# A change to a kernel

A Trainium2 kernel in raw Bass. Each change is traced through the code before it is run; then its result is given, and at the end why.

## The inputs

From the reference program:

~~~python
D_MODEL = 1024
BATCH = 1
SEQ = 1024
DEPTH = 1
GLA_HEADS = 4
GLA_DK = 64
GLA_DV = 128
GLA_RANK = 16
GLA_TAU = 16.0
GLA_CHUNK = 16
DIFF_HEADS = 4
DIFF_DH = 64
DIFF_DV = 2 * DIFF_DH
Q_BLOCK = 128
ALIBI_MAX_BIAS = 8.0
D_FF = 2816
EPS = 1e-6
N_BRANCH = 2
N_MOD = 9
GLA_KW = GLA_HEADS * GLA_DK
GLA_VW = GLA_HEADS * GLA_DV
DIFF_QW = DIFF_HEADS * 2 * DIFF_DH
DIFF_VW = DIFF_HEADS * DIFF_DV
IN_SIZES = (GLA_KW, GLA_KW, GLA_VW, GLA_VW, GLA_RANK, DIFF_QW, DIFF_QW, DIFF_VW, N_BRANCH * D_MODEL)
IN_COLS = GLA_KW * 2 + GLA_VW * 2 + GLA_RANK + DIFF_QW * 2 + DIFF_VW + N_BRANCH * D_MODEL
kernel_name = "hybrid_gla_diffattn_macaron_adaln"
_drawn_inputs = setup_inputs
def setup_inputs(seed: int = 0) -> dict:
    key = jax.random.key(seed)
    ks = jax.random.split(key, 24)
    L, D = DEPTH, D_MODEL
    nrm = jax.random.normal
    def gain(k, n):
        return 1.0 + 0.02 * nrm(k, (L, n), jnp.float32)
    return {
        "x": nrm(ks[0], (BATCH, SEQ, D), jnp.float32),
        "c": nrm(ks[1], (BATCH, D), jnp.float32),
        "w_ada": nrm(ks[2], (L, D, N_MOD * D), jnp.float32) * (0.5 * D ** -0.5),
        "b_ada": 0.02 * nrm(ks[3], (L, N_MOD * D), jnp.float32),
        "ffn1_norm": gain(ks[4], D),
        "ffn1_w_in": nrm(ks[5], (L, D, 2 * D_FF), jnp.float32) * D ** -0.5,
        "ffn1_w_out": nrm(ks[6], (L, D_FF, D), jnp.float32) * D_FF ** -0.5,
        "mix_norm": gain(ks[7], D),
        "w_in": nrm(ks[8], (L, D, IN_COLS), jnp.float32) * D ** -0.5,
        "gla_alpha_w2": nrm(ks[9], (L, GLA_RANK, GLA_KW), jnp.float32) * GLA_RANK ** -0.5,
        "gla_alpha_b": 0.1 * nrm(ks[10], (L, GLA_KW), jnp.float32),
        "gla_head_norm": gain(ks[11], GLA_DV),
        "diff_lq1": 0.1 * nrm(ks[12], (L, DIFF_DH), jnp.float32),
        "diff_lk1": 0.1 * nrm(ks[13], (L, DIFF_DH), jnp.float32),
        "diff_lq2": 0.1 * nrm(ks[14], (L, DIFF_DH), jnp.float32),
        "diff_lk2": 0.1 * nrm(ks[15], (L, DIFF_DH), jnp.float32),
        "diff_head_norm": gain(ks[16], DIFF_DV),
        "w_branch_a": nrm(ks[17], (L, GLA_VW, D), jnp.float32) * GLA_VW ** -0.5,
        "w_branch_b": nrm(ks[18], (L, DIFF_VW, D), jnp.float32) * DIFF_VW ** -0.5,
        "w_out": nrm(ks[19], (L, D, D), jnp.float32) * D ** -0.5,
        "ffn2_norm": gain(ks[20], D),
        "ffn2_w_in": nrm(ks[21], (L, D, 2 * D_FF), jnp.float32) * D ** -0.5,
        "ffn2_w_out": nrm(ks[22], (L, D_FF, D), jnp.float32) * D_FF ** -0.5,
        "final_norm": 1.0 + 0.02 * nrm(ks[23], (D,), jnp.float32),
    }
def setup_inputs(seed=0):
    import zlib
    import numpy as np
    out = dict(_drawn_inputs(seed))
    spreads = {}
    factors = {'b_ada': 2.951,
     'ffn1_norm': 8.0,
     'mix_norm': 8.0,
     'gla_alpha_b': 8.0,
     'gla_head_norm': 23.342,
     'diff_lq1': 7.387,
     'diff_lk1': 3.125,
     'diff_lq2': 64.0,
     'diff_lk2': 6.233,
     'diff_head_norm': 64.0,
     'ffn2_norm': 30.442,
     'final_norm': 8.42}
    for name, (base, spread) in spreads.items():
        noise = np.random.default_rng([zlib.crc32(name.encode()), seed]).standard_normal(out[name].shape)
        drawn = base * np.exp(spread * noise) if base else spread * noise
        out[name] = __import__('jax').numpy.asarray(drawn.astype(out[name].dtype))
    for name, factor in factors.items():
        out[name] = (out[name] * factor).astype(out[name].dtype)
    return out
~~~

## The kernel

This version passes the check below. Parts that the changes do not touch are left out, as marked.

~~~python
import numpy as np
import concourse.bass as bass
from concourse import mybir
from contextlib import ExitStack
F32 = mybir.dt.float32
F32R = mybir.dt.float32r
I32 = mybir.dt.int32
ALU = mybir.AluOpType
ACT = mybir.ActivationFunctionType
AX = mybir.AxisListType
P = 128
D = 1024
S = 1024
KT = D // P
TT = S // P
HALF = S // 2
# ... lines 17 to 39 left out
EC = (LEVELS + 2) * P
# ... lines 41 to 63 left out
def build_program(nc, a, out):
    ctx = ExitStack()
    with ctx:
        def sb(name, shape, dt=F32):
            return ctx.enter_context(nc.sbuf_tensor(name, shape, dt))
        def sem(name):
            return ctx.enter_context(nc.semaphore(name))
# ... lines 71 to 91 left out
        def at(st_, name, shape, dt=F32):
            return st_.enter_context(nc.sbuf_tensor(name, shape, dt))
# ... lines 94 to 102 left out
        with stage() as st_:
            at(st_, "pad_un", [P, (FRONT + 32 * 1024) // 4])
            unf = at(st_, "unf", [P, 4, 4, HALF])
            at(st_, "pad_t4", [P, (48 + 8) * 1024 // 4])
            t4_raw = at(st_, "t4_raw", [P, 4, HALF])
# ... lines 108 to 137 left out
        def un_place(n, hf, k):
            if n == 1:
                return un_b[piece(n, hf, k) % 4]
            return unf[:, hf + 2 * (k // 4), k % 4, :]
# ... lines 142 to 146 left out
        def u_place(n, hf, k):
            if n == 1:
                return u_hi[:, hf, k, :], u_lo[:, hf, k, :]
            hi, lo = block_of(hf, k // 4)
            return hi[:, k % 4, :], lo[:, k % 4, :]
        B00, B10, B11, T4 = block_of(0, 0), block_of(0, 1), block_of(1, 1), (t4[:, 0], t4[:, 1])
        T3, T2, T1 = (t32[:, 0], t32[:, 1]), (t32[:, 2], t32[:, 3]), (t1[:, 0], t1[:, 1])
# ... lines 154 to 184 left out
        mx = sm("mx", [P, 2, 2, 2])
        nmx = sm("nmx", [P, 2, 2])
        lsum = sm("lsum", [P, 2, 2])
        rec = sm("rec", [P, 2, 2])
        ratio = sm("ratio", [P, 2])
        y_hi = [rar[:, j * S:(j + 1) * S] for j in (0, 6, 1, 4)]
        y_lo = [rar[:, j * S:(j + 1) * S] for j in (2, 7, 3, 5)]
        z = [far[:, j * S:(j + 1) * S] for j in (6, 7, 5, 8, 0, 1, 2, 3)]
        sig_b = [far[:, 4 * S + j * HALF:4 * S + (j + 1) * HALF] for j in range(2)]
        h_dram = nc.dram_tensor("h_dram", (P, KT * S), F32).ap()
        ps = [ctx.enter_context(nc.psum_tensor(f"ps{i}", [P, HALF], F32)) for i in range(8)]
        def fm(name):
            return vecT[:, ROWS[name][0]:ROWS[name][1]]
        vec_in = sem("vec_in")
        const_ready = sem("const_ready")
        vec_t = sem("vec_t")
        vecT_ready = sem("vecT_ready")
        c_ready = sem("c_ready")
        x_in = [sem(f"x_in{j}") for j in range(TT)]
        x_t = sem("x_t")
        h_act = sem("h_act")
        ada_in = [sem(f"ada_in{j}") for j in range(KT)]
        ada_used = sem("ada_used")
        half_in = [sem(f"half_in{j}") for j in range(2)]
        half_used = sem("half_used")
        dsh_ready = sem("dsh_ready")
        gate_ready = sem("gate_ready")
        hs_high = sem("hs_high")
        hs_ready = sem("hs_ready")
        hs_used = sem("hs_used")
        combined = sem("combined")
        classic_done = sem("classic_done")
# ... lines 217 to 226 stand in the diff
        w_in_sem = [sem(f"w_loaded{j}") for j in range(SLOTS)]
        w_go = sem("w_go")
        w_high = sem("w_high")
        w_split = sem("w_split")
        unit_done = sem("unit_done")
        sq_ready = sem("sq_ready")
        sq_used = sem("sq_used")
        ln_ready = sem("ln_ready")
        rstd_ready = sem("rstd_ready")
        un_ready = sem("un_ready")
        uhi_ready = sem("uhi_ready")
        un2_ready = sem("un2_ready")
        ulo_dve = sem("ulo_dve")
        ulo_pool = sem("ulo_pool")
        ms_done = sem("ms_done")
        out_half = sem("out_half")
        silu_ready = sem("silu_ready")
        prod_ready = sem("prod_ready")
        hhi_ready = sem("hhi_ready")
        hlo_ready = sem("hlo_ready")
        out_done = sem("out_done")
        acc_done = sem("acc_done")
        y_ready = sem("y_ready")
        low_init = sem("low_init")
        w2_in = sem("w2_in")
        lam_in = sem("lam_in")
        spill = sem("spill")
        low_ready = sem("low_ready")
        z_done = sem("z_done")
        abs_ready = sem("abs_ready")
        ez_ready = sem("ez_ready")
        lz_ready = sem("lz_ready")
# ... lines 259 to 388 left out
        def sq_count(n, hf, k):
            return n * 2 * KT + SQUARES[n].index((hf, k)) + 1
        def add_count(n, hf, k):
            return n * 2 * (KT - 1) + [t for t in SQUARES[n] if t[1] > 0].index((hf, k)) + 1
        def half_added(n, hf):
            return add_count(n, hf, KT - 1)
        def piece(n, hf, k):
            return (2 * n + hf) * KT + k
# ... lines 397 to 407 left out
            return x.rearrange("p (j two r) -> p j two r", two=2, r=P >> (l + 1))[:, :, 1, :]
        def blocks(x, l):
            return x.rearrange("p (j r) -> p j r", r=P >> (l + 1))
        POOL_LEVELS = 6
        def k_products(eng, t, c, levels):
            for l in levels:
                e = first_halves(ed[c][:, l * P:(l + 1) * P], l)
                mult = eng.tensor_tensor(e, e, first_halves(gk[c][:, tile(t)], l), ALU.mult)
            return mult
        def sum_cols(m):
            if isinstance(m, int) and m < 3:
                return (ps[7][:, 0:KT], ps[6][:, KT:2 * KT], ps[0][:, 0:KT])[m]
            return ps[7][:, 0:KT]
        def group_hs(f, g):
            return f * FFN_HS + 8 + 18 * (g - 1)
        def second_hs(f, g):
            return group_hs(f, g) + 11
        def down_hs(f, g):
            return group_hs(f, g + 1) + (0 if isinstance(g, int) and g == GROUPS - 1 else 7)
        def step(f, t, what):
            return STEPS * (f * (FT - CLASSIC) + t - CLASSIC) + what
        def hs_cols(n):
            return slice(n % 2 * HALF, (n % 2 + 1) * HALF)
        def raw_loads(f, r):
            return f * (FFN_LOADS + MIX_LOADS) + r // SLOTS + 1
        def mix_loads(u):
            return FFN_LOADS + u // SLOTS + 1
        def ffn_place(g, i, last):
            if last:
                return i // KT, i % KT
            return i // 4 % 2, 4 * (i // 8) + i % 4
        def outs_before(f, g):
            return f * (14 * (GROUPS - 1) + 15) + 14 * g
# ... lines 441 to 449 stand in the diff
            return {"T1": unf[:, 0, i], "T3": unf[:, 1, i], "T2": unf[:, 3, i], "T4": t4_raw[:, i]}[what]
        def t_place(what, i):
            hi, lo = {"T1": T1, "T2": T2, "T3": T3, "T4": T4}[what]
            return hi[:, i, :], lo[:, i, :]
        @block.sync
        def _(sp):
            def columns(u, w, c):
                if u < SLOTS:
                    sp.wait_ge(hs_ready, (188, 191, 192)[u])
                else:
                    sp.wait_ge(w_split, u - SLOTS + 1)
                sp.dma_start(w_raw[:, u % SLOTS, :].rearrange("p (k m) -> p k m", k=KT),
                             w[:, c].rearrange("(k p) m -> p k m", p=P)).then_inc(w_in_sem[u % SLOTS], 16)
            def ffn_columns(f, slot, c, freed):
                if freed is not None:
                    sp.wait_ge(hs_ready, freed)
                sp.dma_start(w_raw[:, slot, :].rearrange("p (k m) -> p k m", k=KT),
                             W_IN[f][:, c].rearrange("(k p) m -> p k m", p=P)).then_inc(w_in_sem[slot], 16)
            def gate_col(f, slot, t, freed):
                ffn_columns(f, slot, bass.ds(t * P, P), freed)
            def up_col(f, slot, t, freed):
                ffn_columns(f, slot, bass.ds(D_FF + t * P, P), freed)
            def out_rows(f, slot, t, freed):
                sp.wait_ge(hs_ready, freed)
                sp.dma_start(w_raw[:, slot, :], W_OUT[f][bass.ds(t * P, P), :]).then_inc(w_in_sem[slot], 16)
            def ada_whole(m, k):
                if m > 0:
                    sp.wait_ge(ada_used, KT * (m - 1) + k + 1)
                sp.dma_start(ada_full[:, k, :], a["w_ada"][0][k * P:(k + 1) * P, m * D:(m + 1) * D]
                             ).then_inc(ada_in[k], 16)
            def ada_piece(m, q):
                i = 2 * KT * (m - 3) + q
# ... lines 482 to 486 left out
            def ffn(f):
# ... lines 488 to 506 left out
                def body(g, m=None, more=True):
                    b = group_hs(f, g)
                    out_rows(f, 1, 2 * g - 1, b + 6)
                    gate_col(f, 2, 2 * g + 1, b + 7)
                    if m is not None:
                        ada_piece(m, 2)
                        ada_piece(m, 3)
                    up_col(f, 0, 2 * g + 1, b + 10)
                    if m is not None:
                        ada_piece(m, 4)
                    if more:
                        gate_col(f, 1, 2 * g + 2, b + 11)
                    else:
                        out_rows(f, 1, 2 * g, b + 11)
                    if m is not None:
                        for q in range(5, 12):
                            ada_piece(m, q)
                    if more:
                        up_col(f, 2, 2 * g + 2, b + 17)
                        out_rows(f, 0, 2 * g, b + 18)
                    else:
                        out_rows(f, 2, 2 * g + 1, b + 17)
                    if m is not None:
                        for q in range(12, 2 * KT):
                            ada_piece(m, q)
                        if not (isinstance(m, int) and m == N_MOD - 1):
                            ada_piece(m + 1, 0)
                            ada_piece(m + 1, 1)
                first = 1
                if f == 0:
                    first = N_MOD - 2
                    with sp.Fori(1, first - 1) as g:
                        body(g, g + 2)
                    body(first - 1, N_MOD - 1)
                with sp.Fori(first, GROUPS - 1) as g:
                    body(g)
                body(GROUPS - 1, more=False)
# ... lines 544 to 593 left out
        def _(pool):
# ... lines 595 to 628 left out
            def split_unit(u):
# ... lines 630 to 638 left out
                nc.gpsimd.tensor_tensor(w_lo[:, slot, :], w_raw[:, slot, :], w_hi[:, slot, :].bitcast(F32),
                                        ALU.subtract).then_inc(w_split, 1)
# ... lines 641 to 643 left out
            def classic_unit(f, c):
# ... lines 645 to 653 left out
                nc.gpsimd.tensor_tensor(w_lo[:, slot, :], w_raw[:, slot, :], w_hi[:, slot, :].bitcast(F32),
                                        ALU.subtract).then_inc(hs_ready, 2)
            def split_hs(n, ring, src):
                pool.wait_ge(hs_used, n - HS_SLOTS + 1)
                pool.sem_inc(w_go, 1)
                hi, lo = w_hi[:, ring // 2, hs_cols(ring)], w_lo[:, ring // 2, hs_cols(ring)]
                nc.gpsimd.tensor_scalar(hi, src, 1.0, 0.0, ALU.mult, ALU.add).then_inc(hs_high, 1)
                pool.wait_ge(hs_high, n + 1)
                nc.gpsimd.tensor_tensor(lo, src, hi.bitcast(F32), ALU.subtract).then_inc(hs_ready, 1)
            def adds(n, first=0, last=2 * KT):
                for hf, k in SQUARES[n][first:last]:
                    if k == 0:
                        continue
                    pool.wait_ge(sq_ready, sq_count(n, hf, k))
                    c = add_count(n, hf, k)
                    if k >= 2:
                        pool.wait_ge(sq_used, add_count(n, hf, k - 1))
                    nc.gpsimd.tensor_tensor(rstd[n][hf], rstd[n][hf], sq_b[n][c % 2], ALU.add).then_inc(sq_used, 1)
            def lows(n, hf, ks):
                for k in ks:
                    j = piece(n, hf, k)
                    hi, lo = u_place(n, hf, k)
                    pool.wait_ge(un2_ready, j // 2 + 1)
                    nc.gpsimd.tensor_tensor(lo, un_place(n, hf, k), hi.bitcast(F32), ALU.subtract).then_inc(ulo_pool, 1)
            def norm(n):
                if n == 0:
                    adds(n)
                    classic_unit(0, 0)
                    classic_unit(0, 1)
                    lows(n, 0, (1, 3, 5, 7))
                elif n == 1:
                    straight(0, 1)
                    adds(n)
                    lows(n, 0, (1, 3))
                    straight(1, 1)
                    lows(n, 0, (5, 7))
                else:
                    adds(n, 0, 14)
                    classic_unit(1, 0)
                    lows(n, 0, (1, 3))
                    adds(n, 14, 15)
                    lows(n, 0, (5,))
                    adds(n, 15)
                    lows(n, 0, (7,))
                    classic_unit(1, 1)
                lows(n, 1, (1, 3, 5, 7))
                if n == 1:
# ... lines 701 to 724 stand in the diff
                u0, u1 = [w_raw[:, up, j * HALF:(j + 1) * HALF] for j in range(2)]
                c = 4 * (f * (FT - CLASSIC) + t - CLASSIC)
                pool.wait_ge(w_in_sem[gate], 16 * loads[0])
                pool.wait_ge(w_in_sem[up], 16 * loads[1])
                split_hs(n, ring % HS_SLOTS, u0)
                nc.gpsimd.tensor_tensor(s1_raw[:], g0, g1, ALU.add).then_inc(combined, 1)
                nc.gpsimd.tensor_tensor(g0, u0, g0, ALU.subtract).then_inc(combined, 1)
                pool.wait_ge(combined, c + 2)
                nc.gpsimd.tensor_tensor(u0, s1_raw[:], u0, ALU.subtract).then_inc(combined, 1)
                pool.wait_ge(combined, c + 3)
                split_hs(n + 1, (ring + 1) % HS_SLOTS, u0)
                if midway is not None:
                    midway()
                split_hs(n + 2, (ring + 2) % HS_SLOTS, g0)
                split_hs(n + 3, (ring + 3) % HS_SLOTS, s1_raw[:])
                split_hs(n + 4, (ring + 4) % HS_SLOTS, u1)
                split_hs(n + 5, (ring + 5) % HS_SLOTS, g1)
                nc.gpsimd.tensor_tensor(u1, u1, u0, ALU.subtract).then_inc(combined, 1)
                pool.wait_ge(combined, c + 4)
                split_hs(n + 6, (ring + 6) % HS_SLOTS, u1)
            def out_tiles(n, ring, raw, loads):
                for j in range(2):
                    pool.wait_ge(w_in_sem[raw[j]], 16 * loads[j])
                for i in range(4):
# ... lines 749 to 767 stand in the diff
                out_tiles((f + 1) * FFN_HS - 4, 2, (1, 2), (l0, l0))
            norm(0)
            ffn(0)
            pool.wait_ge(mod_ready, N_MOD)
            nc.gpsimd.memset(low, 1.0).then_inc(low_init, 1)
            norm(1)
            straight(3, U_HEAD + SLOTS - 3)
            for t in range(TT):
                if t == 0:
                    pool.wait_ge(gqk_act, 4)
                    pool.wait_ge(gqk_dve, 4)
                for c in range(CT):
                    pool.wait_ge(piece_used, piece_at["E", t, c, 2] + 1)
                    k_products(pool, t, c, range(POOL_LEVELS)).then_inc(mult_pool, 1)
            pool.wait_ge(o_done, TT)
            nc.gpsimd.iota(bias_b, [[-1, S]], base=S - P, channel_multiplier=1,
                           allow_small_or_imprecise_dtypes=True).then_inc(bias_ready, 1)
            pool.wait_ge(bias_ready, 1)
            nc.gpsimd.tensor_scalar(bias_b, bias_b, -DIFF_DH ** 0.5 * 2.0 ** (-ALIBI / DIFF_H), 0.0, ALU.mult,
                                    ALU.add).then_inc(bias_ready, 1)
            pool.wait_ge(bias_ready, 2)
            nc.gpsimd.affine_select(out=bias_b, in_=bias_b, compare_op=ALU.is_ge, fill=-2e36, base=S - P,
                                    pattern=[[-1, S]], channel_multiplier=1).then_inc(bias_ready, 1)
            straight(U_HEAD + SLOTS, MIX_UNITS - U_HEAD - SLOTS)
            norm(2)
            ffn(1)
            adds(3)
        @block.scalar
        def _(act):
            def h_final(n, hf, k):
                if n == 0:
                    act.wait_ge(h_act, 8 * hf + 8)
# ... lines 800 to 806 left out
                    out_ = rstd[n][hf]
                    if k > 0:
                        c = add_count(n, hf, k)
                        if c > 2:
                            act.wait_ge(sq_used, c - 2)
                        out_ = sq_b[n][c % 2]
                    nc.scalar.activation(out_, h[:, k, half(hf)], ACT.Square).then_inc(sq_ready, 1)
            def root(n, hf):
                act.wait_ge(ms_done, 2 * n + hf + 1)
                nc.scalar.activation(rstd[n][hf], ps[2 + hf][:], ACT.Ln, bias=eps_c[:, 0:1],
                                     scale=1.0 / D).then_inc(ln_ready, 1)
                act.wait_ge(ln_ready, 2 * n + hf + 1)
                nc.scalar.activation(rstd[n][hf], rstd[n][hf], ACT.Exp, scale=-0.5).then_inc(rstd_ready, 1)
            def first_root(n, first=0):
                squares(n, first, FIRST_RSTD[n])
                root(n, 0)
                if n != 2:
                    squares(n, FIRST_RSTD[n], 2 * KT)
            def norm(n):
                for hf, k in by_half:
                    if n == 1 and (hf, k) == (0, 4):
                        root(n, 1)
                    if n == 2 and (hf, k) == (0, 4):
                        squares(n, 14, 15)
                    if n == 2 and (hf, k) == (1, 0):
                        squares(n, 15, 16)
                        root(n, 1)
                    j = piece(n, hf, k)
                    sh = mod[:, 3 * n * KT + k:3 * n * KT + k + 1]
                    act.wait_ge(un_ready, j + 1)
                    un = un_place(n, hf, k)
                    nc.scalar.activation(u_place(n, hf, k)[0], un, ACT.Identity, bias=sh).then_inc(uhi_ready, 1)
                    if k % 2:
# ... lines 840 to 849 stand in the diff
            def classic_silu(f, t, hf):
                if (t, hf) in ((0, 0), (1, 1)):
                    act.wait_ge(classic_done, 4 * f + 2 * t + 1)
                else:
                    act.wait_ge(hs_used, f * FFN_HS + 4 * t + 2)
                nc.scalar.activation((g0_b, g1_b)[hf], ps[4 - 4 * t + hf][:], ACT.Silu).then_inc(silu_ready, 1)
            def classic(f):
                def t_highs(what):
                    for i in range(4):
                        t_high(f, what, i)
                t_highs("T2")
                classic_silu(f, 0, 0)
                classic_silu(f, 0, 1)
                t_highs("T1")
                for hf in range(2):
                    act.wait_ge(prod_ready, 4 * f + hf + 1)
                    high(f, 0, 0, hf)
                t_highs("T3")
                act.wait_ge(hlo_ready, 2 * FT * f + 2)
                classic_silu(f, 1, 1)
# ... lines 870 to 877 stand in the diff
            def fast_tile(f, t, jj, n, freed):
                if not (isinstance(t, int) and t == CLASSIC):
                    act.wait_ge(tile_step, step(f, t - 1, PROD1))
                act.wait_ge(hs_used, n + 1)
                nc.scalar.activation(u2_b, ps[0][:], ACT.Copy).then_inc(p1_kept, 1)
                for hf, what in ((1, C11), (0, C10)):
                    act.wait_ge(tile_step, step(f, t, what))
                    g = (g0_b, g1_b)[hf]
                    nc.scalar.activation(g, g, ACT.Silu).then_inc(silu_ready, 1)
                act.wait_ge(hs_used, freed)
                for hf, what in ((0, PROD0), (1, PROD1)):
                    act.wait_ge(tile_step, step(f, t, what))
                    high(f, t, jj, hf)
            def ffn(f):
                classic(f)
                def body(g):
                    b = group_hs(f, g)
                    fast_tile(f, 2 * g, 0, b, b + 11)
                    fast_tile(f, 2 * g + 1, 1, b + 11, b + 11)
                body(1)
                with act.Fori(2, GROUPS) as g:
                    body(g)
            def copy(out_, in_, done, scale=1.0):
                nc.scalar.activation(out_, in_, ACT.Copy, scale=scale).then_inc(done, 1)
            def mixer():
                act.wait_ge(low_init, 1)
                act.wait_ge(unit_done, MB + U_GA + 1)
                for hf in range(2):
                    copy(low[0:GLA_RANK, half(hf)], ps[hf][0:GLA_RANK, :], low_ready)
                for b in range(4):
                    act.wait_ge(z_done, b + 1)
                    nc.scalar.activation(la_b[b], ps[4 + b][:], ACT.Abs).then_inc(abs_ready, 1)
                for b in range(4):
# ... lines 911 to 934 left out
                def decays(t, c):
                    for p in range(3):
                        n = piece_at["E", t, c, p]
                        act.wait_ge(piece_ready, n + 1)
                        lo, hi = p * HALF, min((p + 1) * HALF, EC)
                        e = nc.scalar.activation(ed[c][:, lo:hi], ps[4 + n % 2][:, 0:hi - lo], ACT.Exp)
# ... lines 941 to 1085 left out
                for br in range(2):
# ... lines 1087 to 1091 left out
                    for m in range(KT):
# ... lines 1093 to 1098 left out
                        for hf in range(2):
                            n = 2 * KT * br + 2 * m + hf
                            if early:
# ... lines 1102 to 1104 left out
                                continue
# ... lines 1106 to 1144 left out
        def _(dve):
# ... lines 1146 to 1159 left out
            def chunk_out(m):
                if isinstance(m, int) and m < 3:
                    dve.wait_ge(ada_used, KT * (m + 1))
# ... lines 1163 to 1177 left out
                                               mod[:, 5 * KT + m:5 * KT + m + 1], h[:, m, half(hf)],
                                               ALU.mult, ALU.add).then_inc(res_ready, 1)
            def norm(n):
                dve.wait_ge(scale_ready, n + 1)
                for i in range(2 * KT + 1):
                    if n == 2 and i in (4, 8):
                        out_residual(KT - 2 if i == 4 else KT - 1, 1)
                    if i < 2 * KT:
                        hf, k = by_half[i]
                        j = piece(n, hf, k)
                        if k == 0:
                            dve.wait_ge(rstd_ready, 2 * n + hf + 1)
                        if n == 1 and j >= 4:
                            dve.wait_ge(ulo_pool if k % 2 else ulo_dve, j // 2 - 1)
                        nc.vector.scalar_tensor_tensor(un_place(n, hf, k), h[:, k, half(hf)], scale_c[:, n, k:k + 1],
                                                       rstd[n][hf], ALU.mult, ALU.mult).then_inc(un_ready, 1)
                    if i >= 1:
                        hf, k = by_half[i - 1]
                        if k % 2 == 0:
                            j = piece(n, hf, k)
                            dve.wait_ge(uhi_ready, j + 1)
                            hi, lo = u_place(n, hf, k)
                            nc.vector.scalar_tensor_tensor(lo, un_place(n, hf, k),
                                                           mod[:, 3 * n * KT + k:3 * n * KT + k + 1],
                                                           hi.bitcast(F32), ALU.add, ALU.subtract).then_inc(ulo_dve, 1)
            def t_low(q, what, i):
                hi, lo = t_place(what, i)
                dve.wait_ge(thi_ready, thi_index(q, what, i))
                nc.vector.tensor_tensor(lo, t_raw_place(what, i), hi.bitcast(F32), ALU.subtract).then_inc(tlo_dve, 1)
            def token_sums(q):
                sh = 6 * q * KT + 4
                nc.vector.tensor_tensor(dsh[:, q, :], mod[:, sh:sh + 4], mod[:, sh - 4:sh], ALU.subtract).then_inc(dsh_ready, 1)
# ... lines 1210 to 1217 stand in the diff
                                                   ALU.subtract).then_inc(t_dve, 1)
                    dve.wait_ge(t_dve, t_index(q, "T1", i))
                    nc.vector.scalar_tensor_tensor(u11, u11, shift, u00, ALU.add, ALU.subtract).then_inc(t_dve, 1)
                    dve.wait_ge(t_dve, t_index(q, "T2", i))
# ... lines 1222 to 1228 stand in the diff
                nc.vector.tensor_tensor(hid_lo[:, jj, half(hf)], (g0_b, g1_b)[hf],
                                        hid_hi[:, jj, half(hf)].bitcast(F32), ALU.subtract).then_inc(hlo_ready, 1)
            def classic_prod(f, t, hf):
                dve.wait_ge(silu_ready, 2 * FT * f + 2 * t + (hf if t == 0 else 1 - hf) + 1)
                if (t, hf) in ((0, 0), (1, 1)):
                    dve.wait_ge(classic_done, 4 * f + 2 * t + 2)
                else:
                    dve.wait_ge(hs_used, f * FFN_HS + 4 * t + 4)
                g = (g0_b, g1_b)[hf]
                nc.vector.tensor_tensor(g, g, ps[4 - 4 * t + 2 + hf][:], ALU.mult).then_inc(prod_ready, 1)
            def classic(f):
                t_lows(f, "T2")
                classic_prod(f, 0, 0)
                classic_prod(f, 0, 1)
                t_lows(f, "T1")
                low(f, 0, 0, 0)
                low(f, 0, 0, 1)
                t_lows(f, "T3")
                classic_prod(f, 1, 1)
                t_lows(f, "T4")
                classic_prod(f, 1, 0)
                low(f, 1, 1, 0)
                low(f, 1, 1, 1)
            def fast_tile(f, t, n, piece_of, m=None):
                k = f * (FT - CLASSIC) + t - CLASSIC
                s_ = 2 * (f * FT + t)
                dve.wait_ge(p1_kept, k + 1)
                dve.wait_ge(hs_used, n + 2)
                nc.vector.tensor_tensor(u2_b, u2_b, ps[1][:], ALU.add).then_inc(tile_step, 1)
                piece_of()
                dve.wait_ge(tile_step, step(f, t, U2))
                dve.wait_ge(hs_used, n + 3)
                nc.vector.tensor_tensor(u3_b, u2_b, ps[3][:], ALU.add).then_inc(tile_step, 1)
# ... lines 1262 to 1288 left out
            def ffn(f):
# ... lines 1290 to 1295 left out
                token_sums(f)
                classic(f)
                def body(g, sums=False, m=None):
                    left = iter(range(2 * KT if m is not None else 0))
                    def piece_of():
                        q = next(left, None)
                        if q is not None:
                            ada_piece(m, q)
                    b = group_hs(f, g)
                    fast_tile(f, 2 * g, b, piece_of, g + 1 if sums else None)
                    residual(f, g - 1, False, piece_of)
                    for hf in range(2):
                        low(f, 2 * g, 0, hf)
                    fast_tile(f, 2 * g + 1, b + 11, piece_of)
                    for hf in range(2):
                        low(f, 2 * g + 1, 1, hf)
                    for q in range(2 * KT):
                        piece_of()
                first = 2
                if f == 0:
                    body(1, False, 3)
                    first = N_MOD - 2
                    with dve.Fori(2, first) as g:
                        body(g, True, g + 2)
                    body(first, True)
                    first += 1
                else:
                    body(1)
                with dve.Fori(first, GROUPS) as g:
                    body(g)
# ... lines 1326 to 1330 left out
            def low_part(out_, x, hi, done):
                nc.vector.tensor_tensor(out_, x, hi.bitcast(F32), ALU.subtract).then_inc(done, 1)
            def low_scaled(out_, x, scale, hi, done):
                nc.vector.scalar_tensor_tensor(out_, x, scale, hi.bitcast(F32), ALU.mult, ALU.subtract).then_inc(done, 1)
            def mixer():
                for b in range(4):
                    dve.wait_ge(lz_ready, b + 1)
                    nc.vector.scalar_tensor_tensor(la_b[b], ps[4 + b][:], 0.0, la_b[b], ALU.min,
                                                   ALU.subtract).then_inc(la_ready, 1)
# ... lines 1340 to 1407 left out
                for t in range(TT):
# ... lines 1409 to 1418 left out
                    if t % 2:
                        what, hf = FIRST[t // 2]
                        lo, hi = (dk_lo, dk_hi) if what == "k" else (dq_lo, dq_hi)
                        dve.wait_ge(dqhi, t // 2 + 1)
                        nc.vector.tensor_tensor(lo[:, half(hf)], ps[1][:], hi[:, half(hf)].bitcast(F32),
                                                ALU.subtract).then_inc(dqlo, 1)
# ... lines 1425 to 1592 left out
            nc.vector.tensor_tensor(lams[:, 4:5], lams[:, 3:4], lams[:, 2:3], ALU.subtract).then_inc(lam_ready, 1)
# ... lines 1594 to 1620 left out
        def _(pe):
# ... lines 1622 to 1628 left out
            def first_units():
                for hf in range(2):
                    for i in range(2):
                        pe.wait_ge(w_split, i + 1)
                        for k in range(KT):
                            if i == 0:
                                j = piece(1, hf, k)
                                pe.wait_ge(ulo_pool if k % 2 else ulo_dve, j // 2 + 1)
# ... lines 1637 to 1642 left out
            def chunk_piece(m, k):
# ... lines 1644 to 1647 left out
                mm.then_inc(ada_used, 1)
# ... lines 1649 to 1665 left out
            def classic(f, t):
                n = 2 * f
                for hf in ((0, 1), (1, 0))[t]:
                    for i in range(2):
                        unit = 2 * t + i
                        pe.wait_ge(hs_ready, f * FFN_HS + 2 * unit + 2)
                        if f == 0 and (t, hf, i) == (1, 0, 0):
                            pe.wait_ge(mod_ready, 3)
                        for k in range(KT):
                            if t == 0 and i == 0:
                                j = piece(n, hf, k)
                                pe.wait_ge(ulo_pool if k % 2 else ulo_dve, j // 2 + 1)
                            hi, lo = block_of(hf, k // 4)
                            mm = three(ps[4 - 4 * t + 2 * i + hf][:],
                                       (w_hi[:, unit % SLOTS, tile(k)], w_lo[:, unit % SLOTS, tile(k)]),
                                       (hi[:, k % 4, :], lo[:, k % 4, :]), k == 0, k == KT - 1)
                            if (t, hf, i, k) == (0, 0, 0, 3) and n == 2:
                                mean_square(n, 1)
                            if f == 0 and (t, hf, i) == (0, 0, 0) and k >= 2:
                                chunk_piece(2, k - 2)
                        if f == 0 and (t, hf, i) == (0, 0, 1):
                            chunk_piece(2, KT - 2)
                            chunk_piece(2, KT - 1)
                        if hf == (1, 0)[t]:
                            mm.then_inc(hs_used, 2)
                        else:
                            mm.then_inc(classic_done, 1)
            def product(n, ring, block, bank, first):
                pe.wait_ge(hs_ready, n + 1)
                ring = ring % HS_SLOTS
                hi, lo = block
                for k in range(4):
                    c = slice(ring % 2 * HALF + k * P, ring % 2 * HALF + (k + 1) * P)
                    w = (w_hi[:, ring // 2, c], w_lo[:, ring // 2, c])
                    for q, (i, x) in enumerate(((0, hi), (0, lo), (1, hi))):
                        mm = nc.tensor.matmul(ps[bank][:], w[i], x[:, k, :], start=(first and k == 0 and q == 0),
# ... lines 1702 to 1711 stand in the diff
                    pe.wait_ge(prod_ready, 4 * f + 4)
                else:
                    pe.wait_ge(tile_step, step(f, t - 1, PROD0))
                product(n, ring, B00, 0, True)
                if fresh:
                    sums_in(f, t, "T2")
                product(n + 1, ring + 1, T2, 1, True)
                if fresh:
                    sums_in(f, t, "T3")
                product(n + 2, ring + 2, T3, 3, True)
                if fresh:
                    sums_in(f, t, "T4")
                else:
                    pe.wait_ge(tile_step, step(f, t - 1, C01))
                product(n + 3, ring + 3, T1, 2, True)
                if sums is not None:
                    sums()
                k = f * (FT - CLASSIC) + t - CLASSIC
                pe.wait_ge(p1_kept, k + 1)
                product(n + 4, ring + 4, B10, 0, False)
                pe.wait_ge(tile_step, step(f, t, U3))
                product(n + 5, ring + 5, T4, 3, True)
                pe.wait_ge(tile_step, step(f, t, C11))
                product(n + 6, ring + 6, B11, 2, False)
            def down(f, g, n, ring, norm=None):
                last = norm is not None
                def part(i, j):
                    hf, m = ffn_place(g, i, last)
                    r = (ring + 2 * (m // 4) + j) % HS_SLOTS
                    c = slice(r % 2 * HALF + m % 4 * P, r % 2 * HALF + (m % 4 + 1) * P)
                    for q, (w, x) in enumerate(((w_hi, hid_hi), (w_hi, hid_lo), (w_lo, hid_hi))):
                        mm = nc.tensor.matmul(ps[4 + i % 4][:], w[:, r // 2, c], x[:, j, half(hf)],
                                              start=(j == 0 and q == 0), stop=(j == 1 and q == 2))
# ... lines 1745 to 1769 left out
            def ffn(f):
                classic(f, 0)
                classic(f, 1)
                def body(g, sums=False):
                    n = group_hs(f, g)
                    def add_columns():
                        pe.wait_ge(acc_done, DOWN * (f * GROUPS + g - 1))
                        column_sums(g + 1)
                    fast_tile(f, 2 * g, n, 2, add_columns if sums else None)
                    if sums:
                        pe.wait_ge(mod_ready, g + 2)
                    down(f, g - 1, n + 7, 3)
                    fast_tile(f, 2 * g + 1, n + 11, 1)
                first = 2
                if f == 0:
                    body(1)
                    first = N_MOD - 1
                    with pe.Fori(2, first) as g:
                        body(g, True)
                else:
                    body(1)
                with pe.Fori(first, GROUPS) as g:
                    body(g)
                down(f, GROUPS - 1, (f + 1) * FFN_HS - 4, 2, 2 * f + 1)
            def mixer():
# ... lines 1795 to 1834 left out
                def decays(t, c):
                    for p in range(3):
                        n = piece_at["E", t, c, p]
                        free_piece(n)
                        lo, hi = p * HALF, min((p + 1) * HALF, EC)
                        for q, la in enumerate((la_hi, la_lo)):
                            mm = nc.tensor.matmul(ps[4 + n % 2][:, 0:hi - lo], la[:, t, tile(c)], cum[:, lo:hi],
# ... lines 1842 to 2142 left out
~~~

## The check

Each version is built for the chip and then run in the instruction-level simulator with its race detector on. The run must end, and the outputs must be finite and agree with the reference within bounds. A version can fail by a data race, a semaphore race, a deadlock, NaN or inf, wrong values, a read of memory that it has not written, or a refusal by the build. The simulator fills memory that was never written with NaN and refuses most reads of bytes that still belong to an earlier tile.

## Change 1, to the kernel above

~~~diff
--- before.py
+++ after.py
@@ -217,10 +217,8 @@
         p1_kept = sem("p1_kept")
         tile_step = sem("tile_step")
         t_dve = sem("t_dve")
-        t_pool = sem("t_pool")
         thi_ready = sem("thi_ready")
         tlo_dve = sem("tlo_dve")
-        tlo_pool = sem("tlo_pool")
         ada_sum = sem("ada_sum")
         mod_ready = sem("mod_ready")
         scale_ready = sem("scale_ready")
@@ -441,9 +439,9 @@
         def out_count(f, g, i, last):
             return outs_before(f, g) + i + 1 - (1 if not last and i > 7 else 0)
         def t_index(q, what, i):
-            return 8 * q + 4 * (i // 2) + ("T1", "T3", "T2", "T4").index(what) + 1
+            return 16 * q + 4 * i + ("T1", "T3", "T2", "T4").index(what) + 1
         def tlo_index(q, what, i):
-            return 8 * q + 2 * ("T2", "T1", "T3", "T4").index(what) + i // 2 + 1
+            return 16 * q + 4 * ("T2", "T1", "T3", "T4").index(what) + i + 1
         def thi_index(q, what, i):
             return 16 * q + 4 * ("T2", "T1", "T3", "T4").index(what) + i + 1
         def t_raw_place(what, i):
@@ -701,24 +699,6 @@
                     straight(2, 1)
                 else:
                     classic_unit(n // 2, 2)
-            def t_low(q, what, i):
-                hi, lo = t_place(what, i)
-                pool.wait_ge(thi_ready, thi_index(q, what, i))
-                nc.gpsimd.tensor_tensor(lo, t_raw_place(what, i), hi.bitcast(F32), ALU.subtract).then_inc(tlo_pool, 1)
-            def token_sums(q):
-                pool.wait_ge(uhi_ready, piece(2 * q, 1, KT - 1) + 1)
-                pool.wait_ge(un2_ready, piece(2 * q, 1, KT - 1) // 2 + 1)
-                for i in (1, 3):
-                    u00, u01, u10, u11 = [unf[:, j, i] for j in range(4)]
-                    nc.gpsimd.tensor_tensor(u00, u01, u00, ALU.subtract).then_inc(t_pool, 1)
-                    nc.gpsimd.tensor_tensor(u01, u11, u01, ALU.subtract).then_inc(t_pool, 1)
-                    pool.wait_ge(t_pool, t_index(q, "T1", i))
-                    nc.gpsimd.tensor_tensor(u11, u11, u00, ALU.subtract).then_inc(t_pool, 1)
-                    pool.wait_ge(t_pool, t_index(q, "T2", i))
-                    nc.gpsimd.tensor_tensor(t4_raw[:, i], u10, u11, ALU.subtract).then_inc(t_pool, 1)
-                for what in ("T2", "T1", "T3"):
-                    for i in (1, 3):
-                        t_low(q, what, i)
             def fast_tile(f, t, n, ring, gate, loads, midway=None):
                 up = (gate + 1) % SLOTS
                 g0, g1 = [w_raw[:, gate, j * HALF:(j + 1) * HALF] for j in range(2)]
@@ -749,19 +729,13 @@
                     split_hs(n + i, (ring + i) % HS_SLOTS, w_raw[:, raw[i % 2], i // 2 * HALF:(i // 2 + 1) * HALF])
             def ffn(f):
                 classic_unit(f, 3)
-                if f == 0:
-                    pool.wait_ge(ada_used, 3 * KT)
-                token_sums(f)
-                def t4_lows():
-                    for i in (1, 3):
-                        t_low(f, "T4", i)
                 def body(g, midway=None):
                     b = group_hs(f, g)
                     l0 = f * (FFN_LOADS + MIX_LOADS) + 2 * g
                     fast_tile(f, 2 * g, b, 2, 1, (l0, l0), midway)
                     out_tiles(b + 7, 3, (0, 1), (l0 + 1, l0 + 1))
                     fast_tile(f, 2 * g + 1, b + 11, 1, 2, (l0 + 1, l0 + 2))
-                body(1, t4_lows)
+                body(1)
                 with pool.Fori(2, GROUPS) as g:
                     body(g)
                 l0 = f * (FFN_LOADS + MIX_LOADS) + 2 * GROUPS
@@ -840,10 +814,9 @@
                         act.wait_ge(uhi_ready, j + 1)
                         nc.scalar.activation(un, un, ACT.Identity, bias=sh).then_inc(un2_ready, 1)
             def t_high(q, what, i):
-                done = t_pool if i % 2 else t_dve
-                act.wait_ge(done, t_index(q, "T4" if what == "T2" else what, i))
+                act.wait_ge(t_dve, t_index(q, "T4" if what == "T2" else what, i))
                 if what == "T3":
-                    act.wait_ge(tlo_pool if i % 2 else tlo_dve, tlo_index(q, "T1", i))
+                    act.wait_ge(tlo_dve, tlo_index(q, "T1", i))
                 nc.scalar.activation(t_place(what, i)[0], t_raw_place(what, i), ACT.Copy).then_inc(thi_ready, 1)
             def high(f, t, jj, hf):
                 nc.scalar.activation(hid_hi[:, jj, half(hf)], (g0_b, g1_b)[hf], ACT.Copy).then_inc(hhi_ready, 1)
@@ -870,8 +843,7 @@
                 act.wait_ge(classic_done, 4 * f + 4)
                 t_highs("T4")
                 classic_silu(f, 1, 0)
-                act.wait_ge(tlo_dve, 8 * f + 8)
-                act.wait_ge(tlo_pool, 8 * f + 8)
+                act.wait_ge(tlo_dve, 16 * f + 16)
                 act.wait_ge(prod_ready, 4 * f + 4)
                 for hf in range(2):
                     high(f, 1, 1, hf)
@@ -1210,8 +1182,17 @@
                 dve.wait_ge(dsh_ready, q + 1)
                 dve.wait_ge(uhi_ready, piece(2 * q, 1, KT - 1) + 1)
                 dve.wait_ge(un_ready, piece(2 * q, 1, KT - 1) + 1)
-                for i in (0, 2):
+                dve.wait_ge(ulo_pool, piece(2 * q, 1, KT - 1) // 2 + 1)
+                for i in range(4):
                     u00, u01, u10, u11 = [unf[:, j, i] for j in range(4)]
+                    if i % 2:
+                        nc.vector.tensor_tensor(u00, u01, u00, ALU.subtract).then_inc(t_dve, 1)
+                        nc.vector.tensor_tensor(u01, u11, u01, ALU.subtract).then_inc(t_dve, 1)
+                        dve.wait_ge(t_dve, t_index(q, "T1", i))
+                        nc.vector.tensor_tensor(u11, u11, u00, ALU.subtract).then_inc(t_dve, 1)
+                        dve.wait_ge(t_dve, t_index(q, "T2", i))
+                        nc.vector.tensor_tensor(t4_raw[:, i], u10, u11, ALU.subtract).then_inc(t_dve, 1)
+                        continue
                     shift = mod[:, sh + i:sh + i + 1]
                     nc.vector.tensor_tensor(u00, u01, u00, ALU.subtract).then_inc(t_dve, 1)
                     nc.vector.scalar_tensor_tensor(u01, u11, dsh[:, q, i:i + 1], u01, ALU.add,
@@ -1222,7 +1203,7 @@
                     nc.vector.scalar_tensor_tensor(t4_raw[:, i], u10, shift, u11, ALU.add,
                                                    ALU.subtract).then_inc(t_dve, 1)
             def t_lows(q, what):
-                for i in (0, 2):
+                for i in range(4):
                     t_low(q, what, i)
             def low(f, t, jj, hf):
                 dve.wait_ge(hhi_ready, 2 * (f * FT + t) + hf + 1)
@@ -1702,10 +1683,8 @@
                                               stop=(k == 3 and q == 2), skip_group_check=True)
                 mm.then_inc(hs_used, 1)
             def sums_in(f, t, what):
-                for i in (0, 2):
+                for i in range(4):
                     pe.wait_ge(tlo_dve, tlo_index(f, what, i))
-                for i in (1, 3):
-                    pe.wait_ge(tlo_pool, tlo_index(f, what, i))
             def fast_tile(f, t, n, ring, sums=None):
                 fresh = isinstance(t, int) and t == CLASSIC
                 if fresh:
~~~

### Trace

1. Hunks in diff order.
   - Semaphores `t_pool` and `tlo_pool` disappear.
   - `t_index` becomes `16*q + 4*i + ...`, and `tlo_index` becomes `16*q + 4*what + i + 1`.
   - Pool loses `t_low` and `token_sums`, touching odd slices of `unf`, `t4_raw` and T1 to T4 low parts.
   - Pool `ffn` loses `pool.wait_ge(ada_used, 3 * KT)`, the sums and the `t4_lows` midway hook.
   - ACT `t_high` waits only on `t_dve` and `tlo_dve`; ACT `classic` waits `tlo_dve` at `16 * f + 16`.
   - DVE `token_sums` adds a wait on `ulo_pool`, runs all four i and has a branch for odd i.
   - DVE `t_lows` runs all four i.
   - PE `sums_in` waits on `tlo_dve` for all four i.

2. Numbering of `t_dve`. The increments for one i come in the order u00 (T1), u01 (T3), u11 (T2), `t4_raw` (T4). For q=0, i=0 they are 1, 2, 3, 4; for i=1 they are 5, 6, 7, 8; for i=3 they are 13 to 16. `t_index(0,"T1",1)` = 4+0+1 = 5 and `t_index(0,"T2",1)` = 7. Both name the increment that made the operand. For q=1, i=0 the T1 index is 17, following 16. The even branch uses the same function, so i=2 waits for 9 and 11, also correct.

3. Numbering of `tlo_dve`. DVE `classic` calls T2, T1, T3, T4, each now over i=0..3. The increments are 1-4, 5-8, 9-12 and 13-16, and `tlo_index` gives 1, 5, 9 and 13 for i=0. For q=1 the T4, i=3 value is 32, equal to ACT's `16 * f + 16`. `thi_index` already had four entries per kind and ACT still issues `for i in range(4)`. Every new wait has a matching increment.

4. Does the odd branch compute the right sums? `un_place` gives `unf[:, hf + 2 * (k // 4), k % 4, :]`, so slice i holds k=i and k=i+4. For odd k ACT writes `un` in place with bias `sh`, incrementing `un2_ready`. The shift is therefore already in, and plain subtractions are right: u01-u00, u11-u01, u11-u00, then u10-u11. These are the removed Pool formulas verbatim. The even branch still adds `dsh` and `shift`. Values are unchanged.

5. Are odd slices ready when DVE reads them? The removed Pool code waited on `un2_ready`; DVE has no such direct wait. It has `dve.wait_ge(ulo_pool, piece(2 * q, 1, KT - 1) // 2 + 1)`. For q=0 the piece is 15 and the threshold 8. Pool `norm(0)` runs `lows` over (1,3,5,7) in both halves, 8 increments, each behind `pool.wait_ge(un2_ready, j // 2 + 1)`; the last needs `un2_ready` 8. For q=1 the piece is (2*2+1)*8+7=47, threshold 24, and norms 0, 1 and 2 each give 8. So the wait orders ACT's bias write, through Pool, before DVE's read.

6. Does an overwrite catch a reader? DVE now overwrites u00, u01 and u11 for odd i. The other readers are ACT's high part, covered by `uhi_ready` 16, and Pool's `lows`, which read `un_place` and finish at `ulo_pool` 8. The same wait therefore closes the write-after-read hazard too. PE reads `u_place`, not `unf`.

7. Same-engine hazards in the odd branch. u00 is written and then read by the u11 instruction, after the wait on index 4i+1. u11 is written and then read by the `t4_raw` instruction, after 4i+3. The second instruction reads u01 and u11 from the norm, not the first result; it overwrites u01, which the first reads, in the same form as the even branch of the version that passed. Neighbouring i touch disjoint slices. The Trainium skill's page on VectorE says that DRAIN does not make a same-engine read-after-write safe; each such pair here has a semaphore wait.

8. The removed `ada_used` wait. Question: can `t4_raw` or a T low part overwrite ada data that PE still reads? The aliases are in left-out lines. DVE `chunk_out(m)` for m=2 waits `ada_used` at 24. Its call is in left-out lines, but PE waits `mod_ready` 3 inside `classic(0,1)`, and DVE `classic_prod(0,1,1)` waits on that PE work. The mod chunk must hence come before DVE `classic`, and the only lines left out in `ffn` before `token_sums(f)` are 1290 to 1295. Even slices depended on that already; odd slices join them. ACT's high parts wait on `t_dve`, after the same point.

9. Does later Pool work lean on that wait? The first following writes are `split_hs` and `s1_raw`. `split_hs(8, ...)` waits `hs_used >= 8 - HS_SLOTS + 1`. The ring is indexed by `ring // 2` over three slots, so six entries give 3. `hs_used` goes 2, then 4, and 4 is issued after all eight `chunk_piece(2, ...)` calls. The TensorE page states that matmuls complete in program order. Ada reads are finished before `s1_raw` is written.

10. ACT overlays. T3's high part waits for T1's low at the same i, 5+i, now on `tlo_dve`. DVE produces those in `t_lows(f, "T1")`, before `low(f,0,0,*)`. The T2 high waits for the T4 index of the same i, 4i+4. Odd and even slices keep the same relation, so a per-slice overlay stays guarded. T4 raw is read by DVE up to 16, and ACT waits 16 before `high(f,1,1,hf)`.

11. Deadlock test on the longer DVE queue. DVE: sums, T2 lows, prods (0,0) and (0,1), T1 lows, lows, T3 lows, prod (1,1), T4 lows, prod (1,0). ACT: T2 highs, silus (0,0) and (0,1), T1 highs, highs, T3 highs, silu (1,1), T4 highs, silu (1,0), wait 16. Each DVE item needs an ACT item already passed. T3 highs need T1 lows, issued by DVE earlier. `ulo_pool` 8 needs Pool norm work whose `lows` wait on ACT's `un2_ready`, which follows finished DVE norm outputs. For f=1, Pool reaches 24 in `norm(2)` before `classic_unit(1, 2)`. No cycle appears.

12. PE `sums_in` reaches 4, 12 and 16 for T2, T3 and T4; T1, used by `product(n + 3, ...)`, is covered since 16 exceeds 8. Pool's `midway` defaults to None, so `body(1)` is legal. The new DVE operands are fp32 or float32r SBUF tensors over all partitions. No printed line still names a removed semaphore; left-out lines cannot be checked.

13. Weighing. No fault is found. The riskiest new access is DVE's in-place update of odd `unf` slices, closed by `dve.wait_ge(ulo_pool, ...)` with thresholds 8 and 24. What remains open is unseen aliasing of the odd T slices. The forecast is a pass.

Verdict before the run: it passes the check (chance of passing: 90 in 100).

### Result

The version passed the check. It also gave the right result on a Trainium2 chip.

## Why change 1 passed

A near version failed with a data race:

~~~text
RaceCondition: Single-core race (core 0)
WRITE(unf) without proper synchronization with prior op READ(unf) which is Pool instruction #80, but this WRITE is only synchronized with Pool instructions through #79.
Prior Instruction I-802 :  PL TensorTensor wait:S[un2_ready]>=5 out=[dt.float32r@t4_set+2560:[[4096, 128], [1, 512]]] in=[dt.float32@unf_set+2560:[[8192, 128], [1, 512]], dt.float32@t4_set+512:[[4096, 128], [1, 512]]] op=AluOpType.subtract  update:S[ulo_pool]++1
[cut]
~~~

From that version to this one:

~~~diff
--- before.py
+++ after.py
@@ -218,8 +218,6 @@
         tile_step = sem("tile_step")
         t_dve = sem("t_dve")
-        t_pool = sem("t_pool")
         thi_ready = sem("thi_ready")
         tlo_dve = sem("tlo_dve")
-        tlo_pool = sem("tlo_pool")
         ada_sum = sem("ada_sum")
         mod_ready = sem("mod_ready")
@@ -1185,5 +1183,5 @@
                 dve.wait_ge(uhi_ready, piece(2 * q, 1, KT - 1) + 1)
                 dve.wait_ge(un_ready, piece(2 * q, 1, KT - 1) + 1)
-                dve.wait_ge(un2_ready, piece(2 * q, 1, KT - 1) // 2 + 1)
+                dve.wait_ge(ulo_pool, piece(2 * q, 1, KT - 1) // 2 + 1)
                 for i in range(4):
                     u00, u01, u10, u11 = [unf[:, j, i] for j in range(4)]
~~~

DVE now overwrites the odd `unf` slices in place. Pool's `lows` reads those slices, and the overwrite is no longer on Pool's own queue. The near version waited on `un2_ready` at `piece(2 * q, 1, KT - 1) // 2 + 1`. That value shows ACT's bias write is done, but not Pool's subtraction.

The message names that reader: Pool #80 waits `un2_ready` >= 5, reads `unf_set+2560` and increments `ulo_pool`. The threshold 5 fits piece 9 (hf 1, k 1), and element 2560 = (4 + 1) * 512 is `unf[:, 1, 1]`. The write is not printed as an instruction; likely it is the i=1 update of u01, `nc.vector.tensor_tensor(u01, u11, u01, ALU.subtract)`.

The passing version waits `ulo_pool` at 8 for q=0 and 24 for q=1. Each `lows` subtraction adds one, 8 per norm, and each follows its own `un2_ready` wait. One wait thus orders both ACT's write and Pool's read before the overwrite. The rule, from the code and the message, is that what orders the overwrite must prove the last reader's completion, not just the event that released the reader. Dropping the two unused semaphores is inert in the printed lines.

The trace in hindsight. The forecast was right, by the real cause. Steps 5 and 6 decided it: they found that `ulo_pool` 8 and 24 cover both ACT's write and Pool's read.

Step 8 is false where it says "DVE `classic_prod(0,1,1)` waits on that PE work". That product waits `classic_done` 4, which PE reaches in the hf=1 pass, before the `mod_ready` 3 wait at `(1, 0, 0)`. The product that depends on the wait is `classic_prod(0,1,0)`, through `hs_used` 8. The conclusion that the chunk precedes DVE `classic` still holds, as `classic` prints no `chunk_out`.

Steps 8 and 12 rested partly on left-out lines. The simulator pass settles their doubts about aliases and removed names for the build and simulator; the chip run gave the right result.

To carry over. When in-place updates move from one engine's queue to another, check that the new engine waits on the completion of every old reader of those bytes, not only on the semaphore that let that reader start.
